# A change to a kernel

A Trainium2 kernel in Tile. Each change is traced through the code before it is run; then its result is given, and at the end why.

## The inputs

From the reference program:

~~~python
D_MODEL = 1024
BATCH = 1
SEQ = 1024
DEPTH = 2
N_MIXERS = 2
N_ATTN_LAYERS = (DEPTH + N_MIXERS - 1) // N_MIXERS
N_GMLP_LAYERS = DEPTH // N_MIXERS
HEAD_DIM = 64
N_HEADS = D_MODEL // HEAD_DIM
N_KV_HEADS = N_HEADS // 4
KV_GROUP = N_HEADS // N_KV_HEADS
Q_WIDTH = N_HEADS * HEAD_DIM
KV_WIDTH = N_KV_HEADS * HEAD_DIM
QKV_WIDTH = Q_WIDTH + 2 * KV_WIDTH
Q_BLOCK = 128
ROPE_THETA = 10000.0
ROPE_PAIRS_AXIS = HEAD_DIM // 4
GRID_W = 64
GMLP_FFN = 6 * D_MODEL
GMLP_HALF = GMLP_FFN // 2
GMLP_CHUNK = 128
GMLP_GROUPS = 16
GMLP_GROUP_WIDTH = GMLP_HALF // GMLP_GROUPS
MLP_HIDDEN = 4 * D_MODEL
N_MOD = 6
EPS = 1e-6
kernel_name = "hybrid_gqa_gmlp_adaln_encoder"
_drawn_inputs = setup_inputs
def setup_inputs(seed: int = 0) -> dict:
    key = jax.random.key(seed)
    ks = jax.random.split(key, 20)
    def nrm(k, shape, scale):
        return jax.random.normal(k, shape, jnp.float32) * scale
    return {
        "x": nrm(ks[0], (BATCH, SEQ, D_MODEL), 1.0),
        "c": nrm(ks[1], (BATCH, D_MODEL), 1.0),
        "ada_w": nrm(ks[2], (DEPTH, D_MODEL, N_MOD * D_MODEL), 0.5 * D_MODEL ** -0.5),
        "ada_b": nrm(ks[3], (DEPTH, N_MOD * D_MODEL), 0.01),
        "norm1_g": 1.0 + nrm(ks[4], (DEPTH, D_MODEL), 0.05),
        "norm2_g": 1.0 + nrm(ks[5], (DEPTH, D_MODEL), 0.05),
        "attn_w_qkv": nrm(ks[6], (N_ATTN_LAYERS, D_MODEL, QKV_WIDTH), D_MODEL ** -0.5),
        "attn_q_norm_g": 1.0 + nrm(ks[7], (N_ATTN_LAYERS, HEAD_DIM), 0.05),
        "attn_k_norm_g": 1.0 + nrm(ks[8], (N_ATTN_LAYERS, HEAD_DIM), 0.05),
        "attn_w_o": nrm(ks[9], (N_ATTN_LAYERS, Q_WIDTH, D_MODEL), Q_WIDTH ** -0.5),
        "gmlp_w_in": nrm(ks[10], (N_GMLP_LAYERS, D_MODEL, GMLP_FFN), D_MODEL ** -0.5),
        "gmlp_b_in": nrm(ks[11], (N_GMLP_LAYERS, GMLP_FFN), 0.01),
        "gmlp_ln_g": 1.0 + nrm(ks[12], (N_GMLP_LAYERS, GMLP_HALF), 0.05),
        "gmlp_ln_b": nrm(ks[13], (N_GMLP_LAYERS, GMLP_HALF), 0.01),
        "gmlp_w_s": nrm(ks[14], (N_GMLP_LAYERS, GMLP_GROUPS, GMLP_CHUNK, GMLP_CHUNK), GMLP_CHUNK ** -0.5),
        "gmlp_b_s": 1.0 + nrm(ks[15], (N_GMLP_LAYERS, GMLP_GROUPS, GMLP_CHUNK), 0.05),
        "gmlp_w_out": nrm(ks[16], (N_GMLP_LAYERS, GMLP_HALF, D_MODEL), GMLP_HALF ** -0.5),
        "mlp_w_in": nrm(ks[17], (DEPTH, D_MODEL, MLP_HIDDEN), D_MODEL ** -0.5),
        "mlp_w_out": nrm(ks[18], (DEPTH, MLP_HIDDEN, D_MODEL), MLP_HIDDEN ** -0.5),
    }
def setup_inputs(seed=0):
    import zlib
    import numpy as np
    out = dict(_drawn_inputs(seed))
    spreads = {}
    factors = {'norm1_g': 3.169,
     'attn_q_norm_g': 8.0,
     'attn_k_norm_g': 8.0,
     'gmlp_b_in': 8.0,
     'gmlp_ln_g': 5.684,
     'gmlp_ln_b': 48.039,
     'gmlp_b_s': 5.513}
    for name, (base, spread) in spreads.items():
        noise = np.random.default_rng([zlib.crc32(name.encode()), seed]).standard_normal(out[name].shape)
        drawn = base * np.exp(spread * noise) if base else spread * noise
        out[name] = __import__('jax').numpy.asarray(drawn.astype(out[name].dtype))
    for name, factor in factors.items():
        out[name] = (out[name] * factor).astype(out[name].dtype)
    return out
~~~

## The kernel

This version passes the check below.

~~~python
import math
from contextlib import ExitStack
import numpy as np
import concourse.bass as bass
import concourse.tile as tile
from concourse import mybir
from concourse._compat import with_exitstack
from concourse.masks import make_identity
F32 = mybir.dt.float32
F32R = mybir.dt.float32r
AF = mybir.ActivationFunctionType
ALU = mybir.AluOpType
AX = mybir.AxisListType
PSUM = bass.MemoryType.PSUM
P = 128
D = 1024
KT = 8
SEQ = 1024
HALF = 512
NH = 16
NKV = 4
HD = 64
EPS = 1e-6
CB = 512
INS = (
    "xT", "cond", "ada", "ada_b", "ng", "wqkv", "qkg", "wo", "wu", "wv", "bu", "bv",
    "lng", "lnb", "ws", "bs", "wgo", "wi", "wm", "rope", "sel",
)
@with_exitstack
def encoder_kernel(ctx: ExitStack, tc: tile.TileContext, t: dict, out: bass.AP):
    nc = tc.nc
    V, S, G, T = nc.vector, nc.scalar, nc.gpsimd, nc.tensor
    const = ctx.enter_context(tc.tile_pool(name="const", bufs=1))
    wpool = ctx.enter_context(tc.tile_pool(name="wpool", bufs=3))
    small = ctx.enter_context(tc.tile_pool(name="small", bufs=4))
    arena = ctx.enter_context(tc.tile_pool(name="arena", bufs=ARENA))
    uid = [0]
    def nm(s):
        uid[0] += 1
        return f"{s}_{uid[0]}"
    def pin(ins):
        tc.keep_in_program_order(ins)
    def slot(dt=F32, shape=(P, 512)):
        return arena.tile(list(shape), dt, tag="g", name=nm("g"))
    def f32(ap):
        return ap.bitcast(F32)
    ident = const.tile([P, P], F32, name="ident")
    make_identity(nc, ident)
    identr = const.tile([P, P], F32R, name="identr")
    V.tensor_copy(identr, ident)
    ones = const.tile([P, P], F32, name="ones")
    V.memset(ones, 1.0)
    epst = const.tile([P, 1], F32, name="epst")
    V.memset(epst, EPS)
    def load_w(src, shape, eng_hi, eng_lo, rpool=None):
        raw = (rpool or wpool).tile([P] + list(shape), F32, tag="wr", name=nm("wr"), bufs=None if rpool else RAW)
        nc.sync.dma_start(raw, src)
        hi = wpool.tile([P] + list(shape), F32R, tag="wh", name=nm("wh"))
        lo = wpool.tile([P] + list(shape), F32R, tag="wl", name=nm("wl"))
        if eng_hi is S:
            S.copy(hi, raw)
        else:
            eng_hi.tensor_copy(hi, raw)
        eng_lo.tensor_tensor(lo, raw, f32(hi), ALU.subtract)
        return hi, lo
    mod = const.tile([P, 2, 6, KT], F32, name="mod")
    adab = const.tile([P, 2, 6, KT], F32, name="adab")
    ng = const.tile([P, 2, 2, KT], F32, name="ng")
    amod = const.tile([P, 2, 2, KT], F32, name="amod")
    condb = const.tile([P, D], F32, name="condb")
    def mod_load(layer, j, k, rpool=None, pool_eng=False):
        raw = (rpool or wpool).tile([P, D], F32, tag="wr", name=nm("ada"), bufs=None if rpool else RAW)
        ld = nc.sync.dma_start(raw, t["ada"][layer, j * KT + k])
        if not rpool:
            pin(ld)
        acc = mod[:, layer, j, k : k + 1]
        if pool_eng:
            G.tensor_tensor(raw, raw, condb, ALU.mult)
            S.activation(raw, raw, AF.Identity, accum_out=acc)
            S.activation(acc, acc, AF.Identity, bias=adab[:, layer, j, k : k + 1])
        else:
            ins = V.scalar_tensor_tensor(raw, raw, 1.0, condb, ALU.mult, ALU.mult, accum_out=acc)
            if not rpool:
                pin(ins)
            V.tensor_tensor(acc, acc, adab[:, layer, j, k : k + 1], ALU.add)
    def mod_scale(layer, which, k):
        V.scalar_tensor_tensor(amod[:, layer, which, k : k + 1], mod[:, layer, 3 * which + 1, k : k + 1],
                               1.0, ng[:, layer, which, k : k + 1], ALU.add, ALU.mult)
    pending = [(0, j, k) for j in (2, 4, 3, 5) for k in range(KT)]
    pending += [(1, j, k) for j in (1, 0, 2, 4, 3, 5) for k in range(KT)]
    def mods(n, rpool=None):
        for _ in range(min(n, len(pending))):
            layer, j, k = pending.pop(0)
            mod_load(layer, j, k, rpool)
            if j in (1, 4):
                mod_scale(layer, j // 3, k)
    def rsqrt_small(ms, n):
        sd = small.tile([P, n], F32, tag="sd", name=nm("sd"))
        S.activation(sd, ms, AF.Sqrt)
        y = small.tile([P, n], F32, tag="y", name=nm("y"))
        V.reciprocal(y, sd)
        e = small.tile([P, n], F32, tag="e", name=nm("e"))
        V.tensor_tensor(e, y, y, ALU.mult)
        V.tensor_tensor(e, e, ms, ALU.mult)
        V.tensor_scalar(e, e, -0.5, 1.5, ALU.mult, ALU.add)
        r = small.tile([P, n], F32, tag="r", name=nm("r"))
        V.tensor_tensor(r, y, e, ALU.mult)
        return r
    def sq_sum(xt):
        acc = None
        for k in range(KT):
            sq = slot()
            S.activation(sq, xt[k], AF.Square)
            if acc is None:
                acc = sq
            else:
                V.tensor_tensor(acc, acc, sq, ALU.add)
        return acc
    def norm_rstd(acc, pp):
        ps = pp.tile([P, 4], F32, tag="mm", name=nm("ss"))
        for j in range(4):
            T.matmul(ps[:, j : j + 1], acc[:, j * P : (j + 1) * P], ones[:, 0:1], start=True, stop=True)
        ms = small.tile([P, 4], F32, tag="ms", name=nm("ms"))
        V.tensor_scalar(ms, ps, 1.0 / D, EPS, ALU.mult, ALU.add)
        r = rsqrt_small(ms, 4)
        dg = slot()
        for j in range(4):
            V.tensor_scalar_mul(dg[:, j * P : (j + 1) * P], ident, r[:, j : j + 1])
        ps = pp.tile([P, HALF], F32, tag="mm", name=nm("rb"))
        T.matmul(ps, ones, dg, start=True, stop=True)
        rb = slot()
        S.copy(rb, ps)
        return rb
    def norm_u(xk, layer, which, k, rb):
        u = slot()
        V.scalar_tensor_tensor(u, xk, amod[:, layer, which, k : k + 1], rb, ALU.mult, ALU.mult)
        return u
    def norm_hl(u, layer, which, k):
        sh = mod[:, layer, 3 * which, k : k + 1]
        hi = slot(F32R)
        S.activation(hi, u, AF.Identity, bias=sh)
        lo = slot(F32R)
        V.scalar_tensor_tensor(lo, u, sh, f32(hi), ALU.add, ALU.subtract)
        return hi, lo
    def norm(xt, layer, which, pp, acc=None):
        rb = norm_rstd(acc or sq_sum(xt), pp)
        us, hs = [], []
        for k in range(KT + 1):
            if k < KT:
                us.append(norm_u(xt[k], layer, which, k, rb))
            if k:
                hs.append(norm_hl(us[k - 1], layer, which, k - 1))
        return hs
    def load_x(hf):
        xs = []
        for k in range(KT):
            x_ = slot()
            nc.sync.dma_start(x_, t["xT"][k * P : (k + 1) * P, hf * HALF : (hf + 1) * HALF])
            xs.append(x_)
        return xs
    rowsum = const.tile([P, 8, NH], F32, name="rowsum")
    with ExitStack() as es:
        pp = es.enter_context(tc.tile_pool(name="ppq", bufs=8, space=PSUM))
        qraw = es.enter_context(tc.tile_pool(name="qraw", bufs=RAWQ))
        qn = {}
        kst = {}
        vt = {}
        def heads(ap, n):
            return ap[:, : n * HD].rearrange("p (h d) -> p h d", d=HD)
        def qk_rope(src, nh, i, tt):
            n = nh * HD
            dst, t2 = slot(), slot()
            ca = rt[i][0][:, tt * HD : (tt + 1) * HD].unsqueeze(1).broadcast_to([P, nh, HD])
            V.tensor_tensor(heads(dst, nh), heads(src, nh), ca, ALU.mult)
            xv, tv = heads(src, nh), heads(t2, nh)
            for a, b in ((0, 32), (32, 0)):
                sb = rt[i][1][:, tt * HD + a : tt * HD + a + 32].unsqueeze(1).broadcast_to([P, nh, 32])
                V.tensor_tensor(tv[:, :, a : a + 32], xv[:, :, b : b + 32], sb, ALU.mult)
            G.tensor_tensor(dst[:, :n], dst[:, :n], t2[:, :n], ALU.add)
            return dst
        def qkv_release(hf, cb, pss):
            n = 256 if cb == 0 else 512
            raws = []
            for j in range(4):
                raw = slot()
                S.copy(raw[:, :n], pss[j][:, :n])
                raws.append(raw)
                if cb == 0:
                    v_ = slot(F32R)
                    vv = v_.rearrange("p (g s d) -> p g s d", g=NKV, s=2)
                    pv = pss[j][:, 256:].rearrange("p (g d) -> p g d", g=NKV)
                    S.copy(vv[:, :, 0], pv)
                    V.tensor_tensor(vv[:, :, 1], pv, f32(vv[:, :, 0]), ALU.subtract)
                    vt[hf * 4 + j] = v_
            return raws
        def qkv_evac(hf, cb, raws):
            nh, i = (NKV, 1) if cb == 0 else (8, 0)
            n = nh * HD
            ss = small.tile([P, 4, nh], F32, tag="qss", name=nm("qss"))
            for j in range(4):
                sq = slot()
                S.activation(sq[:, :n], raws[j][:, :n], AF.Square)
                V.tensor_reduce(ss[:, j], heads(sq, nh), AX.X, ALU.add)
            ms = ss.rearrange("p a b -> p (a b)")
            V.tensor_scalar(ms, ms, 1.0 / HD, EPS, ALU.mult, ALU.add)
            r = rsqrt_small(ms, 4 * nh)
            kk = []
            def finish(j):
                dst = qk_rope(raws[j], nh, i, hf * 4 + j)
                G.tensor_tensor(heads(dst, nh), heads(dst, nh),
                                r[:, j * nh : (j + 1) * nh].unsqueeze(2).broadcast_to([P, nh, HD]), ALU.mult)
                return dst
            for j in range(4):
                if cb:
                    if hf and cb == 2:
                        deferred.append(lambda j=j: qn.update({(4 + j, 1): finish(j)}))
                    else:
                        qn[(hf * 4 + j, cb - 1)] = finish(j)
                    continue
                dst = finish(j)
                kh, kl = slot(F32R), slot(F32R)
                src = heads(dst, NKV).unsqueeze(2).broadcast_to([P, NKV, 2, HD])
                hv = kh.rearrange("p (g s d) -> p g s d", g=NKV, s=2)
                S.copy(hv, src)
                V.tensor_tensor(kl.rearrange("p (g s d) -> p g s d", g=NKV, s=2), src, f32(hv), ALU.subtract)
                kk.append((kh, kl))
            if cb == 0:
                kstacks(hf, kk)
        def kstacks(hf, kk):
            for g in range(NKV):
                for s in range(2):
                    pt = pp.tile([P, 512], F32R, tag="mm", name=nm("kt"))
                    for j in range(4):
                        T.transpose(pt[:, j * P : (j + 1) * P], kk[j][s][:, g * P : (g + 1) * P], identr)
                    d_ = slot(F32R)
                    S.copy(d_, f32(pt))
                    kst[(g, hf, s)] = d_
        def qkv_mm(hf, cbs, get_h):
            ps = {cb: [pp.tile([P, 512], F32, tag="mm", name=nm("qkv")) for j in range(4)] for cb in cbs}
            for kp in range(4):
                hp = get_h(kp)
                for cb in cbs:
                    wh, wl = load_w(t["wqkv"][cb, kp], (2, CB), S, G, qraw)
                    for i in range(2):
                        k = 2 * kp + i
                        for j in range(4):
                            p_ = ps[cb][j]
                            hh = hp[i][0][:, j * P : (j + 1) * P]
                            hl = hp[i][1][:, j * P : (j + 1) * P]
                            T.matmul(p_, hh, wh[:, i], start=k == 0, stop=False)
                            T.matmul(p_, hh, wl[:, i], start=False, stop=False)
                            T.matmul(p_, hl, wh[:, i], start=False, stop=k == KT - 1)
            return [ps[cb] for cb in cbs]
        deferred = []
        xs = load_x(0)
        nc.sync.dma_start(condb, t["cond"].broadcast_to([P, D]))
        acc0 = sq_sum(xs)
        S.activation(condb, condb, AF.Silu)
        for l in range(2):
            nc.sync.dma_start(adab[:, l], t["ada_b"][l])
            nc.sync.dma_start(ng[:, l], t["ng"][l])
        rb = norm_rstd(acc0, pp)
        hs = []
        xs1 = []
        def first_h(kp):
            us = []
            for k in (2 * kp, 2 * kp + 1):
                mod_load(0, 1, k, qraw)
                mod_scale(0, 0, k)
                mod_load(0, 0, k, qraw, True)
            for k in (2 * kp, 2 * kp + 1):
                us.append(norm_u(xs[k], 0, 0, k, rb))
            for i in range(2):
                hs.append(norm_hl(us[i], 0, 0, 2 * kp + i))
            if kp == 2:
                xs1.extend(load_x(1))
            return hs[2 * kp : 2 * kp + 2]
        pk, pq = qkv_mm(0, (0, 1), first_h)
        acc1 = sq_sum(xs1)
        rk = qkv_release(0, 0, pk)
        cs = [slot(), slot()]
        nc.sync.dma_start(cs[0], t["rope"][0])
        nc.sync.dma_start(cs[1], t["rope"][1])
        gb = slot()
        for i in range(2):
            for s in range(2):
                nc.sync.dma_start(gb[:, (2 * i + s) * HD : (2 * i + s + 1) * HD],
                                  t["qkg"][i, s : s + 1].broadcast_to([P, HD]))
        rt = []
        for i in range(2):
            row = []
            for s in range(2):
                r_ = slot()
                g_ = gb[:, (2 * i + s) * HD : (2 * i + s + 1) * HD]
                V.scalar_tensor_tensor(
                    r_.rearrange("p (a d) -> p a d", d=HD),
                    cs[s].rearrange("p (a d) -> p a d", d=HD),
                    0.125 if i == 0 else 1.0,
                    g_.unsqueeze(1).broadcast_to([P, 8, HD]), ALU.mult, ALU.mult)
                row.append(r_)
            rt.append(row)
        hs1 = norm(xs1, 0, 0, pp, acc1)
        rq = qkv_release(0, 1, pq)
        (ps,) = qkv_mm(0, (2,), lambda kp: hs[2 * kp : 2 * kp + 2])
        qkv_evac(0, 0, rk)
        qkv_evac(0, 1, rq)
        rq = qkv_release(0, 2, ps)
        (ps,) = qkv_mm(1, (0,), lambda kp: hs1[2 * kp : 2 * kp + 2])
        qkv_evac(0, 2, rq)
        rk = qkv_release(1, 0, ps)
        (ps,) = qkv_mm(1, (1,), lambda kp: hs1[2 * kp : 2 * kp + 2])
        qkv_evac(1, 0, rk)
        rq = qkv_release(1, 1, ps)
        (ps,) = qkv_mm(1, (2,), lambda kp: hs1[2 * kp : 2 * kp + 2])
        qkv_evac(1, 1, rq)
        rq = qkv_release(1, 2, ps)
        qkv_evac(1, 2, rq)
        del hs, hs1, xs, xs1, rb, ps, pk, pq, rk, rq, acc1
    ot = {}
    with ExitStack() as es:
        ppool = es.enter_context(tc.tile_pool(name="ppool", bufs=PBUFS))
        ps_s = es.enter_context(tc.tile_pool(name="ps_s", bufs=2, space=PSUM))
        ps_t = es.enter_context(tc.tile_pool(name="ps_t", bufs=TB, space=PSUM))
        ps_o = es.enter_context(tc.tile_pool(name="ps_o", bufs=OB, space=PSUM))
        def q_stage(qq, g):
            qh = []
            for j in range(2):
                q_ = qn[(2 * qq + j, g // 2)]
                src = q_[:, (g % 2) * 256 : (g % 2) * 256 + 256].rearrange("p (h d) -> p h d", h=4)
                d_ = slot(F32R)
                dv = d_.rearrange("p (h s d) -> p h s d", h=4, s=2)
                V.tensor_copy(dv[:, :, 0], src)
                V.tensor_tensor(dv[:, :, 1], src, f32(dv[:, :, 0]), ALU.subtract)
                qh.append(d_)
            return qh
        def q_trans(qh):
            qst = []
            for hp in range(2):
                pt = ps_t.tile([P, 512], F32R, tag="t", name=nm("qt"))
                for h in range(2):
                    for j in range(2):
                        pin(T.transpose(pt[:, (2 * h + j) * P : (2 * h + j + 1) * P],
                                        qh[j][:, (2 * hp + h) * P : (2 * hp + h + 1) * P], identr))
                d_ = slot(F32R)
                S.copy(d_, f32(pt))
                qst.append(d_)
            return qst
        class Unit:
            pass
        def s_stage(u, j):
            ps = ps_s.tile([P, SEQ], F32, tag="s", name=nm("s"))
            lhs = u.qst[u.h4 // 2][:, ((u.h4 % 2) * 2 + j) * P : ((u.h4 % 2) * 2 + j + 1) * P]
            for sh in range(2):
                for s in range(2):
                    pin(T.matmul(ps[:, sh * 512 : (sh + 1) * 512], lhs, kst[(u.g, sh, s)],
                                 start=s == 0, stop=s == 1))
            mx = small.tile([P, 1], F32, tag="mx", name=nm("mx"))
            pin(V.tensor_reduce(mx, ps, AX.X, ALU.max, negate=True))
            u.s.append((ps, mx))
        def e_stage(u, j):
            ps, mx = u.s[j]
            p_ = ppool.tile([P, SEQ], F32, tag="p", name=nm("p"))
            pin(S.activation(p_, ps, AF.Exp, bias=mx,
                             accum_out=rowsum[:, 2 * u.qq + j, u.head : u.head + 1]))
            u.p.append(p_)
        def t_stage(u, sp):
            pt = ps_t.tile([P, 512], F32, tag="t", name=nm("t"))
            for s in range(2):
                for j in range(2):
                    pin(T.transpose(pt[:, (2 * s + j) * P : (2 * s + j + 1) * P],
                                    u.p[j][:, (2 * sp + s) * P : (2 * sp + s + 1) * P], ident))
            pf = slot()
            pin(S.copy(pf, pt))
            u.t.append(pf)
        def h_stage(u, sp):
            pf = u.t[sp]
            hi, lo = slot(F32R), slot(F32R)
            pin(V.tensor_copy(hi, pf))
            e = V if sp in DVE_LO else G
            pin(e.tensor_tensor(lo, pf, f32(hi), ALU.subtract))
            u.pt.append((hi, lo))
        def v_stage(u, sp):
            if sp == 0:
                u.po = ps_o.tile([P, 256], F32, tag="o", name=nm("o"))
            hi, lo = u.pt[sp]
            for s in range(2):
                st = 2 * sp + s
                for part, src in ((0, hi), (1, lo)):
                    pin(T.matmul(u.po, vt[st][:, u.g * P : (u.g + 1) * P], src[:, s * 256 : (s + 1) * 256],
                                 start=st == 0 and part == 0, stop=st == 7 and part == 1))
            if sp < 3:
                return
            dt, hf = u.head // 2, u.qq // 2
            if (dt, hf) not in ot:
                ot[(dt, hf)] = slot()
            a = (u.head % 2) * 64
            b = 64 - a
            dst = ot[(dt, hf)][a : a + 64, (u.qq % 2) * 256 : (u.qq % 2) * 256 + 256]
            pin(S.copy(dst, u.po[b : b + 64]))
            u.fin = (dst, u.po[a : a + 64])
        def f_stage(u, _):
            dst, src = u.fin
            pin(V.tensor_tensor(dst, src, dst, ALU.add))
        stages = dict(s=s_stage, e=e_stage, t=t_stage, h=h_stage, v=v_stage, f=f_stage)
        units = []
        for qq in range(4):
            for g in range(NKV):
                for h4 in range(4):
                    u = Unit()
                    u.qq, u.g, u.h4, u.head = qq, g, h4, 4 * g + h4
                    u.s, u.p, u.t, u.pt = [], [], [], []
                    units.append(u)
        nu = len(units)
        nxt = q_trans(q_stage(0, 0))
        for i in range(nu + 2):
            u0 = units[i] if i < nu else None
            u1 = units[i - 1] if 0 < i <= nu else None
            u2 = units[i - 2] if i > 1 else None
            if u0:
                if i % 4 == 0:
                    qst = nxt
                u0.qst = qst
            for op in ORDER.split():
                f, w, j = op[0], int(op[1]), int(op[2])
                u = (u0, u1, u2)[w]
                if u:
                    stages[f](u, j)
            if i % 4 == 1 and i + 3 < nu:
                qh = q_stage(units[i + 3].qq, units[i + 3].g)
            if i % 4 == 2 and i + 2 < nu:
                nxt = q_trans(qh)
            if deferred:
                deferred.pop(0)()
            elif i % 2:
                mods(1)
        del qn, kst, vt
    pp = ctx.enter_context(tc.tile_pool(name="pp", bufs=8, space=PSUM))
    adar = ctx.enter_context(tc.tile_pool(name="adar", bufs=2))
    x = [None, None]
    def bank(s="mm"):
        return pp.tile([P, 512], F32, tag="mm", name=nm(s))
    sel = [slot(F32R, (32, 512)), slot(F32R, (32, 512))]
    for i in range(2):
        raw = slot(F32, (32, 512))
        nc.sync.dma_start(raw, t["sel"][:, i * 512 : (i + 1) * 512])
        V.tensor_copy(sel[i], raw)
    def wo_half(hf):
        ri = small.tile([P, 4, NH], F32, tag="ri", name=nm("ri"), bufs=1)
        V.reciprocal(ri, rowsum[:, 4 * hf : 4 * hf + 4])
        rs = small.tile([P, 4, 2, NH], F32R, tag="rs", name=nm("rs"), bufs=1)
        V.tensor_copy(rs[:, :, 0], ri)
        V.tensor_tensor(rs[:, :, 1], ri, f32(rs[:, :, 0]), ALU.subtract)
        pt = pp.tile([32, 512], F32R, tag="mm", name=nm("rt"))
        for j in range(4):
            T.transpose(pt[:, j * P : (j + 1) * P], rs[:, j].rearrange("p s h -> p (s h)"), identr)
        rT = slot(F32R, (32, 512))
        S.copy(rT, f32(pt))
        on = []
        for dt in range(8):
            pb = bank("bc")
            T.matmul(pb, sel[dt // 4][:, (dt % 4) * P : (dt % 4 + 1) * P], rT, start=True, stop=True)
            o_ = ot[(dt, hf)]
            V.tensor_tensor(o_, o_, pb, ALU.mult)
            hi, lo = slot(F32R), slot(F32R)
            S.copy(hi, o_)
            V.tensor_tensor(lo, o_, f32(hi), ALU.subtract)
            on.append((hi, lo))
        xs = load_x(hf)
        for m in range(KT):
            wh, wl = load_w(t["wo"][m], (KT, P), S, G)
            ps = bank("wo")
            for k in range(KT):
                T.matmul(ps, wh[:, k], on[k][0], start=k == 0, stop=False)
                T.matmul(ps, wh[:, k], on[k][1], start=False, stop=False)
                T.matmul(ps, wl[:, k], on[k][0], start=False, stop=k == KT - 1)
            V.scalar_tensor_tensor(xs[m], ps, mod[:, 0, 2, m : m + 1], xs[m], ALU.mult, ALU.add)
        x[hf] = xs
    def mlp_evac(ps):
        r = slot()
        S.activation(r, ps, AF.Relu)
        hi, lo = slot(F32R), slot(F32R)
        S.activation(hi, r, AF.Square)
        V.tensor_tensor(r, r, r, ALU.mult)
        V.tensor_tensor(lo, r, f32(hi), ALU.subtract)
        return hi, lo
    def mlp_in(layer, m, hs, hid, halves):
        mods(2, adar)
        wh, wl = load_w(t["wi"][layer, m], (KT, P), S, G)
        ps = {hf: bank("in") for hf in halves}
        for k in range(KT):
            for hf in halves:
                T.matmul(ps[hf], wh[:, k], hs[hf][k][0], start=k == 0, stop=False)
                T.matmul(ps[hf], wh[:, k], hs[hf][k][1], start=False, stop=False)
            for hf in halves:
                T.matmul(ps[hf], wl[:, k], hs[hf][k][0], start=False, stop=k == KT - 1)
        for hf in halves:
            hid[(m, hf)] = mlp_evac(ps[hf])
    def out_block(wsrc, g, hid, b, halves, done=None):
        for mp in range(4):
            wh, wl = load_w(wsrc[b, mp], (2, 4, P), S, G)
            for i in range(2):
                m = 2 * mp + i
                ps = {hf: bank("out") for hf in halves}
                for kt in range(4):
                    for hf in halves:
                        hi, lo = hid[(4 * b + kt, hf)]
                        T.matmul(ps[hf], wh[:, i, kt], hi, start=kt == 0, stop=False)
                        T.matmul(ps[hf], wh[:, i, kt], lo, start=False, stop=False)
                    for hf in halves:
                        hi, lo = hid[(4 * b + kt, hf)]
                        T.matmul(ps[hf], wl[:, i, kt], hi, start=False, stop=kt == 3)
                for hf in halves:
                    V.scalar_tensor_tensor(x[hf][m], ps[hf], g[:, m : m + 1], x[hf][m], ALU.mult, ALU.add)
                    if done:
                        done(hf, m)
    def mlp(layer, hA, normB, tail, done=None):
        hs = {0: hA}
        hid = {}
        for m in range(4):
            mlp_in(layer, m, hs, hid, (0,))
        hs[1] = normB()
        for m in range(4):
            mlp_in(layer, m, hs, hid, (1,))
        for b in range(1, 8):
            mlp_in(layer, 4 * b, hs, hid, (0, 1))
            out_block(t["wm"][layer], mod[:, layer, 5], hid, b - 1, (0, 1))
            for m in range(4 * b + 1, 4 * b + 4):
                mlp_in(layer, m, hs, hid, (0, 1))
        out_block(t["wm"][layer], mod[:, layer, 5], hid, 7, (0,), done)
        r = tail()
        out_block(t["wm"][layer], mod[:, layer, 5], hid, 7, (1,), done)
        return r
    wo_half(0)
    hA = norm(x[0], 0, 1, pp)
    wo_half(1)
    bu = const.tile([P, 24], F32, name="bu")
    lng = const.tile([P, 24], F32, name="lng")
    lnb = const.tile([P, 24], F32, name="lnb")
    nc.sync.dma_start(bu, t["bu"])
    nc.sync.dma_start(lng, t["lng"])
    nc.sync.dma_start(lnb, t["lnb"])
    def mlp0_tail():
        return norm(x[0], 1, 0, pp)
    def mlp0_normB():
        return norm(x[1], 0, 1, pp)
    hA = mlp(0, hA, mlp0_normB, mlp0_tail)
    pieces = {}
    for ct in range(24):
        i, r = divmod(ct, 3)
        if r == 0:
            pieces[ct] = ((2 * i, 0, P),)
        elif r == 1:
            pieces[ct] = ((2 * i, 0, 64), (2 * i + 1, 64, 64))
        else:
            pieces[ct] = ((2 * i + 1, 0, P),)
    ws = []
    bt = [slot() for _ in range(6)]
    def gmlp_consts():
        for i in range(4):
            w_ = slot()
            nc.sync.dma_start(w_, t["ws"][:, i * 512 : (i + 1) * 512])
            ws.append(w_)
        for i in range(4):
            ps = bank("rs")
            T.matmul(ps, ones, ws[i], start=True, stop=True)
            bb = slot()
            nc.sync.dma_start(bb, t["bs"][:, i * 512 : (i + 1) * 512].broadcast_to([P, 512]))
            for ct in range(24):
                for g, a, n in pieces[ct]:
                    if g // 4 == i:
                        V.scalar_tensor_tensor(
                            bt[ct // 4][a : a + n, (ct % 4) * P : (ct % 4 + 1) * P],
                            ps[a : a + n, (g % 4) * P : (g % 4 + 1) * P], lnb[a : a + n, ct : ct + 1],
                            bb[a : a + n, (g % 4) * P : (g % 4 + 1) * P], ALU.mult, ALU.add)
    def gmlp_half(hf, hs):
        st = small.tile([P, 4, 6, 6], F32, tag="st", name=nm("st"), bufs=2)
        vs = []
        for cb in range(6):
            ps = [bank("v") for _ in range(4)]
            bvt = slot()
            nc.sync.dma_start(bvt, t["bv"][:, cb * CB : (cb + 1) * CB].broadcast_to([P, CB]))
            for kp in range(4):
                wh, wl = load_w(t["wv"][cb, kp], (2, CB), S, G)
                for i in range(2):
                    k = 2 * kp + i
                    for j in range(4):
                        hh = hs[k][0][:, j * P : (j + 1) * P]
                        hl = hs[k][1][:, j * P : (j + 1) * P]
                        T.matmul(ps[j], hh, wh[:, i], start=k == 0, stop=False)
                        T.matmul(ps[j], hh, wl[:, i], start=False, stop=False)
                        T.matmul(ps[j], hl, wh[:, i], start=False, stop=k == KT - 1)
            row = []
            for j in range(4):
                v_ = slot()
                V.tensor_tensor(v_, ps[j], bvt, ALU.add)
                S.activation(v_, v_, AF.Gelu)
                V.bn_stats(st[:, j, cb], v_)
                row.append(v_)
            vs.append(row)
        mv = small.tile([P, 4, 2], F32, tag="mv", name=nm("mv"), bufs=2)
        for j in range(4):
            V.bn_aggr(mv[:, j], st[:, j].rearrange("p a b -> p (a b)"))
        ms = small.tile([P, 4], F32, tag="ms", name=nm("ms"))
        V.tensor_scalar(ms, mv[:, :, 1], EPS, None, ALU.add)
        r = rsqrt_small(ms, 4)
        nmr = small.tile([P, 4], F32, tag="nmr", name=nm("nmr"))
        V.scalar_tensor_tensor(nmr, mv[:, :, 0], -1.0, r, ALU.mult, ALU.mult)
        for cb in range(6):
            for j in range(4):
                V.tensor_scalar(vs[cb][j], vs[cb][j], r[:, j : j + 1], nmr[:, j : j + 1], ALU.mult, ALU.add)
        us = {}
        uv = {}
        def u_block(b):
            for ct in range(4 * b, 4 * b + 4):
                wh, wl = load_w(t["wu"][ct], (KT, P), S, G)
                ps = bank("u")
                for k in range(KT):
                    T.matmul(ps, wh[:, k], hs[k][0], start=k == 0, stop=False)
                    T.matmul(ps, wh[:, k], hs[k][1], start=False, stop=False)
                    T.matmul(ps, wl[:, k], hs[k][0], start=False, stop=k == KT - 1)
                u_ = slot()
                S.activation(u_, ps, AF.Gelu, bias=bu[:, ct : ct + 1])
                us[ct] = u_
        def mix_block(b):
            for ct in range(4 * b, 4 * b + 4):
                ps = bank("mix")
                c0 = (ct % 4) * P
                for j in range(4):
                    for g, a, n in pieces[ct]:
                        T.matmul(ps[a : a + n, j * P : (j + 1) * P], vs[b][j][:, c0 + a : c0 + a + n],
                                 ws[g // 4][:, (g % 4) * P : (g % 4 + 1) * P], start=True, stop=True)
                w_ = slot()
                V.scalar_tensor_tensor(
                    w_.rearrange("p (n q) -> p n q", n=4), ps.rearrange("p (n q) -> p n q", n=4),
                    lng[:, ct : ct + 1],
                    bt[ct // 4][:, c0 : c0 + P].unsqueeze(1).broadcast_to([P, 4, P]), ALU.mult, ALU.add)
                V.tensor_tensor(w_, w_, us.pop(ct), ALU.mult)
                hi, lo = slot(F32R), slot(F32R)
                S.copy(hi, w_)
                V.tensor_tensor(lo, w_, f32(hi), ALU.subtract)
                uv[(ct, hf)] = (hi, lo)
        u_block(0)
        for b in range(6):
            mix_block(b)
            if b < 5:
                u_block(b + 1)
            out_block(t["wgo"], mod[:, 1, 2], uv, b, (hf,))
    gmlp_consts()
    gmlp_half(0, hA)
    hB = norm(x[1], 1, 0, pp)
    gmlp_half(1, hB)
    hA = norm(x[0], 1, 1, pp)
    def store(hf, m):
        nc.sync.dma_start(out[m * P : (m + 1) * P, hf * HALF : (hf + 1) * HALF], x[hf][m])
    mlp(1, hA, lambda: norm(x[1], 1, 1, pp), lambda: None, store)
ARENA = 73
PBUFS = 4
RAW = 2
RAWQ = 4
DVE_LO = ()
TB = 3
OB = 1
ORDER = "s00 t10 t11 h10 e00 s01 h11 v20 v21 t12 e01 v22 v23 h12 t13 f20 h13"
def _pack(inp):
    a = {k: np.ascontiguousarray(v) for k, v in inp.items()}
    t = {}
    t["xT"] = a["x"][0].T
    t["cond"] = a["c"]
    t["ada"] = a["ada_w"].transpose(0, 2, 1).reshape(2, 48, P, D)
    t["ada_b"] = a["ada_b"].reshape(2, 6, KT, P).transpose(0, 3, 1, 2)
    t["ng"] = np.stack([a["norm1_g"], a["norm2_g"]], 1).reshape(2, 2, KT, P).transpose(0, 3, 1, 2)
    perm = np.concatenate([np.arange(0, HD, 2), np.arange(1, HD, 2)])
    hp = (np.arange(20)[:, None] * HD + perm[None]).reshape(-1)
    w = a["attn_w_qkv"][0]
    wq, wk, wv = w[:, hp[:1024]], w[:, hp[1024:1280]], w[:, 1280:]
    w = np.concatenate([wk, wv, wq], 1)
    t["wqkv"] = w.reshape(4, 2, P, 3, CB).transpose(3, 0, 2, 1, 4)
    sw = np.concatenate([perm[32:], perm[:32]])
    gq, gk = a["attn_q_norm_g"][0], a["attn_k_norm_g"][0]
    t["qkg"] = np.stack([np.stack([gq[perm], gq[sw]]), np.stack([gk[perm], gk[sw]])])
    t["wo"] = a["attn_w_o"][0].reshape(KT, P, KT, P).transpose(2, 1, 0, 3)
    gw = a["gmlp_w_in"][0]
    t["wu"] = gw[:, :3072].reshape(KT, P, 24, P).transpose(2, 1, 0, 3)
    t["wv"] = gw[:, 3072:].reshape(4, 2, P, 6, CB).transpose(3, 0, 2, 1, 4)
    t["bu"] = a["gmlp_b_in"][0, :3072].reshape(24, P).T
    t["bv"] = a["gmlp_b_in"][:, 3072:]
    t["lng"] = a["gmlp_ln_g"][0].reshape(24, P).T
    t["lnb"] = a["gmlp_ln_b"][0].reshape(24, P).T
    t["ws"] = a["gmlp_w_s"][0].transpose(2, 0, 1).reshape(P, 2048)
    t["bs"] = a["gmlp_b_s"].reshape(1, 2048)
    t["wgo"] = a["gmlp_w_out"][0].reshape(6, 4, P, 4, 2, P).transpose(0, 3, 2, 4, 1, 5)
    t["wi"] = a["mlp_w_in"].reshape(2, KT, P, 32, P).transpose(0, 3, 2, 1, 4)
    t["wm"] = a["mlp_w_out"].reshape(2, 8, 4, P, 4, 2, P).transpose(0, 1, 4, 3, 5, 2, 6)
    pos = np.arange(SEQ)
    row = (pos // 64 - 8).astype(np.float32)
    col = (pos % 64 - 32).astype(np.float32)
    inv = (10000.0 ** (-np.arange(16, dtype=np.float32) / np.float32(16))).astype(np.float32)
    ang = np.concatenate([row[:, None] * inv, col[:, None] * inv], -1).astype(np.float64)
    cos, sin = np.cos(ang), np.sin(ang)
    rope = np.stack([np.concatenate([cos, cos], -1), np.concatenate([-sin, sin], -1)]).astype(np.float32)
    t["rope"] = rope.reshape(2, 8, P, HD).transpose(0, 2, 1, 3).reshape(2, P, 512)
    sel = np.zeros((32, KT, P), np.float32)
    for dt in range(KT):
        for m in range(P):
            sel[2 * dt + m // 64, dt, m] = 1.0
            sel[16 + 2 * dt + m // 64, dt, m] = 1.0
    t["sel"] = sel.reshape(32, KT * P)
    return {k: np.ascontiguousarray(t[k]) for k in INS}
def kernel(**inputs):
    import concourse.bacc as _bacc
    from concourse.bass_utils import run_bass_kernel_spmd as _run
    t = _pack({k: np.asarray(v) for k, v in inputs.items()})
    nc = _bacc.Bacc("TRN2", target_bir_lowering=False, num_devices=1)
    arrays, aps = {}, {}
    for k, v in t.items():
        arrays[f"in_{k}_dram"] = v
        aps[k] = nc.dram_tensor(f"in_{k}_dram", v.shape, mybir.dt.from_np(v.dtype), kind="ExternalInput").ap()
    out = nc.dram_tensor("out_0_dram", (D, SEQ), F32, kind="ExternalOutput").ap()
    with tile.TileContext(nc) as tc:
        encoder_kernel(tc, aps, out)
    r = _run(nc, [arrays], core_ids=[0])
    got = r.results[0]["out_0_dram"]
    return np.ascontiguousarray(np.asarray(got).T)[None]
~~~

## The check

Each version is built for the chip and then run in the instruction-level simulator with its race detector on. The run must end, and the outputs must be finite and agree with the reference within bounds. A version can fail by a data race, a semaphore race, a deadlock, NaN or inf, wrong values, a read of memory that it has not written, or a refusal by the build. The simulator fills memory that was never written with NaN and refuses most reads of bytes that still belong to an earlier tile. Tile gives a tile its slot at its first write; tiles of one tag take their slots in the order in which the code first writes them, while other ready work may be reordered; a deadlock over slots is found when the kernel is built. The race detector takes semaphore waits and drains, with what follows from them, as order. Queue order serves between TensorE's matmuls and transposes, except in the row-tile case below; on another engine it does not order a compute instruction's write after an earlier compute instruction's read, whatever the distance. It also counts as data races, when nothing orders them, two engines on one PSUM bank and 32-partition quadrant, reads included; two matmuls from different row tiles of one tiling mode into one bank and quadrant; and two Pool instructions in which different Q7 cores both read or both write the same 16 partitions, the cores being counted from each operand's start partition. A wait on an engine's compute instruction covers its earlier compute instructions. Most reads of SBUF or PSUM bytes last written under another tensor's name are refused, padding included.

## Change 1, to the kernel above

~~~diff
--- before.py
+++ after.py
@@ -52,16 +52,49 @@
     V.memset(ones, 1.0)
     epst = const.tile([P, 1], F32, name="epst")
     V.memset(epst, EPS)
-    def load_w(src, shape, eng_hi, eng_lo, rpool=None):
-        raw = (rpool or wpool).tile([P] + list(shape), F32, tag="wr", name=nm("wr"), bufs=None if rpool else RAW)
+    kv, kw = (2, CB), (KT, P)
+    plan = [(("wqkv", cb, kp), kv) for kp in range(4) for cb in (0, 1)]
+    plan += [(("wqkv", cb, kp), kv) for cb in (2, 0, 1, 2) for kp in range(4)]
+    plan += [(("wo", m), kw) for _ in range(2) for m in range(KT)]
+    def plan_mlp(l):
+        p = [(("wi", l, m), kw) for _ in range(2) for m in range(4)]
+        for b in range(1, 8):
+            p += [(("wi", l, 4 * b), kw)]
+            p += [(("wm", l, b - 1, mp), (2, 4, P)) for mp in range(4)]
+            p += [(("wi", l, m), kw) for m in range(4 * b + 1, 4 * b + 4)]
+        return p + [(("wm", l, 7, mp), (2, 4, P)) for _ in range(2) for mp in range(4)]
+    plan += plan_mlp(0)
+    for _ in range(2):
+        plan += [(("wv", cb, kp), kv) for cb in range(6) for kp in range(4)]
+        plan += [(("wu", ct), kw) for ct in range(4)]
+        for b in range(6):
+            if b < 5:
+                plan += [(("wu", ct), kw) for ct in range(4 * b + 4, 4 * b + 8)]
+            plan += [(("wgo", b, mp), (2, 4, P)) for mp in range(4)]
+    plan += plan_mlp(1)
+    issued = []
+    def issue_w():
+        key, shape = plan[len(issued)]
+        rpool = qraw if key[0] == "wqkv" else wpool
+        raw = rpool.tile([P] + list(shape), F32, tag="wr", name=nm("wr"), bufs=RAWQ if rpool is qraw else RAW)
+        src = t[key[0]]
+        for i in key[1:]:
+            src = src[i]
         nc.sync.dma_start(raw, src)
         hi = wpool.tile([P] + list(shape), F32R, tag="wh", name=nm("wh"))
         lo = wpool.tile([P] + list(shape), F32R, tag="wl", name=nm("wl"))
-        if eng_hi is S:
-            S.copy(hi, raw)
-        else:
-            eng_hi.tensor_copy(hi, raw)
-        eng_lo.tensor_tensor(lo, raw, f32(hi), ALU.subtract)
+        S.copy(hi, raw)
+        G.tensor_tensor(lo, raw, f32(hi), ALU.subtract)
+        issued.append((key, hi, lo))
+    used = [0]
+    def load_w(*key):
+        i = used[0]
+        used[0] += 1
+        while len(issued) < min(i + 1 + AHEAD, len(plan)):
+            issue_w()
+        k, hi, lo = issued[i]
+        issued[i] = None
+        assert k == key, (k, key)
         return hi, lo
     mod = const.tile([P, 2, 6, KT], F32, name="mod")
     adab = const.tile([P, 2, 6, KT], F32, name="adab")
@@ -142,8 +175,8 @@
         lo = slot(F32R)
         V.scalar_tensor_tensor(lo, u, sh, f32(hi), ALU.add, ALU.subtract)
         return hi, lo
-    def norm(xt, layer, which, pp, acc=None):
-        rb = norm_rstd(acc or sq_sum(xt), pp)
+    def norm(xt, layer, which, rb=None):
+        rb = rb or norm_rstd(sq_sum(xt), pp)
         us, hs = [], []
         for k in range(KT + 1):
             if k < KT:
@@ -224,8 +257,7 @@
                 S.copy(hv, src)
                 V.tensor_tensor(kl.rearrange("p (g s d) -> p g s d", g=NKV, s=2), src, f32(hv), ALU.subtract)
                 kk.append((kh, kl))
-            if cb == 0:
-                kstacks(hf, kk)
+            return kk
         def kstacks(hf, kk):
             for g in range(NKV):
                 for s in range(2):
@@ -235,12 +267,14 @@
                     d_ = slot(F32R)
                     S.copy(d_, f32(pt))
                     kst[(g, hf, s)] = d_
-        def qkv_mm(hf, cbs, get_h):
+        def qkv_mm(hf, cbs, get_h, hooks=None):
             ps = {cb: [pp.tile([P, 512], F32, tag="mm", name=nm("qkv")) for j in range(4)] for cb in cbs}
             for kp in range(4):
+                if hooks and kp in hooks:
+                    hooks[kp]()
                 hp = get_h(kp)
                 for cb in cbs:
-                    wh, wl = load_w(t["wqkv"][cb, kp], (2, CB), S, G, qraw)
+                    wh, wl = load_w("wqkv", cb, kp)
                     for i in range(2):
                         k = 2 * kp + i
                         for j in range(4):
@@ -275,9 +309,19 @@
             if kp == 2:
                 xs1.extend(load_x(1))
             return hs[2 * kp : 2 * kp + 2]
+        st = {}
+        def get0(kp):
+            return hs[2 * kp : 2 * kp + 2]
+        def get1(kp):
+            return hs1[2 * kp : 2 * kp + 2]
+        def hook_norm1():
+            st["rb"] = norm_rstd(acc1, pp)
+            st["rq"] = qkv_release(0, 1, pq)
         pk, pq = qkv_mm(0, (0, 1), first_h)
         acc1 = sq_sum(xs1)
         rk = qkv_release(0, 0, pk)
+        (ps,) = qkv_mm(0, (2,), get0, {1: hook_norm1})
+        hs1 = norm(xs1, 0, 0, st["rb"])
         cs = [slot(), slot()]
         nc.sync.dma_start(cs[0], t["rope"][0])
         nc.sync.dma_start(cs[1], t["rope"][1])
@@ -299,23 +343,20 @@
                     g_.unsqueeze(1).broadcast_to([P, 8, HD]), ALU.mult, ALU.mult)
                 row.append(r_)
             rt.append(row)
-        hs1 = norm(xs1, 0, 0, pp, acc1)
-        rq = qkv_release(0, 1, pq)
-        (ps,) = qkv_mm(0, (2,), lambda kp: hs[2 * kp : 2 * kp + 2])
-        qkv_evac(0, 0, rk)
-        qkv_evac(0, 1, rq)
-        rq = qkv_release(0, 2, ps)
-        (ps,) = qkv_mm(1, (0,), lambda kp: hs1[2 * kp : 2 * kp + 2])
-        qkv_evac(0, 2, rq)
+        kk = qkv_evac(0, 0, rk)
+        rq2 = qkv_release(0, 2, ps)
+        (ps,) = qkv_mm(1, (0,), get1, {2: lambda: kstacks(0, kk)})
+        qkv_evac(0, 1, st["rq"])
         rk = qkv_release(1, 0, ps)
-        (ps,) = qkv_mm(1, (1,), lambda kp: hs1[2 * kp : 2 * kp + 2])
-        qkv_evac(1, 0, rk)
+        (ps,) = qkv_mm(1, (1,), get1)
+        kk1 = qkv_evac(1, 0, rk)
+        qkv_evac(0, 2, rq2)
         rq = qkv_release(1, 1, ps)
-        (ps,) = qkv_mm(1, (2,), lambda kp: hs1[2 * kp : 2 * kp + 2])
+        (ps,) = qkv_mm(1, (2,), get1, {2: lambda: kstacks(1, kk1)})
         qkv_evac(1, 1, rq)
         rq = qkv_release(1, 2, ps)
         qkv_evac(1, 2, rq)
-        del hs, hs1, xs, xs1, rb, ps, pk, pq, rk, rq, acc1
+        del hs, hs1, xs, xs1, rb, ps, pk, pq, rk, rq, rq2, kk, kk1, acc0, acc1, st
     ot = {}
     with ExitStack() as es:
         ppool = es.enter_context(tc.tile_pool(name="ppool", bufs=PBUFS))
@@ -467,7 +508,7 @@
             on.append((hi, lo))
         xs = load_x(hf)
         for m in range(KT):
-            wh, wl = load_w(t["wo"][m], (KT, P), S, G)
+            wh, wl = load_w("wo", m)
             ps = bank("wo")
             for k in range(KT):
                 T.matmul(ps, wh[:, k], on[k][0], start=k == 0, stop=False)
@@ -485,7 +526,7 @@
         return hi, lo
     def mlp_in(layer, m, hs, hid, halves):
         mods(2, adar)
-        wh, wl = load_w(t["wi"][layer, m], (KT, P), S, G)
+        wh, wl = load_w("wi", layer, m)
         ps = {hf: bank("in") for hf in halves}
         for k in range(KT):
             for hf in halves:
@@ -497,7 +538,7 @@
             hid[(m, hf)] = mlp_evac(ps[hf])
     def out_block(wsrc, g, hid, b, halves, done=None):
         for mp in range(4):
-            wh, wl = load_w(wsrc[b, mp], (2, 4, P), S, G)
+            wh, wl = load_w(*wsrc, b, mp)
             for i in range(2):
                 m = 2 * mp + i
                 ps = {hf: bank("out") for hf in halves}
@@ -523,15 +564,15 @@
             mlp_in(layer, m, hs, hid, (1,))
         for b in range(1, 8):
             mlp_in(layer, 4 * b, hs, hid, (0, 1))
-            out_block(t["wm"][layer], mod[:, layer, 5], hid, b - 1, (0, 1))
+            out_block(("wm", layer), mod[:, layer, 5], hid, b - 1, (0, 1))
             for m in range(4 * b + 1, 4 * b + 4):
                 mlp_in(layer, m, hs, hid, (0, 1))
-        out_block(t["wm"][layer], mod[:, layer, 5], hid, 7, (0,), done)
+        out_block(("wm", layer), mod[:, layer, 5], hid, 7, (0,), done)
         r = tail()
-        out_block(t["wm"][layer], mod[:, layer, 5], hid, 7, (1,), done)
+        out_block(("wm", layer), mod[:, layer, 5], hid, 7, (1,), done)
         return r
     wo_half(0)
-    hA = norm(x[0], 0, 1, pp)
+    hA = norm(x[0], 0, 1)
     wo_half(1)
     bu = const.tile([P, 24], F32, name="bu")
     lng = const.tile([P, 24], F32, name="lng")
@@ -540,9 +581,9 @@
     nc.sync.dma_start(lng, t["lng"])
     nc.sync.dma_start(lnb, t["lnb"])
     def mlp0_tail():
-        return norm(x[0], 1, 0, pp)
+        return norm(x[0], 1, 0)
     def mlp0_normB():
-        return norm(x[1], 0, 1, pp)
+        return norm(x[1], 0, 1)
     hA = mlp(0, hA, mlp0_normB, mlp0_tail)
     pieces = {}
     for ct in range(24):
@@ -580,7 +621,7 @@
             bvt = slot()
             nc.sync.dma_start(bvt, t["bv"][:, cb * CB : (cb + 1) * CB].broadcast_to([P, CB]))
             for kp in range(4):
-                wh, wl = load_w(t["wv"][cb, kp], (2, CB), S, G)
+                wh, wl = load_w("wv", cb, kp)
                 for i in range(2):
                     k = 2 * kp + i
                     for j in range(4):
@@ -612,7 +653,7 @@
         uv = {}
         def u_block(b):
             for ct in range(4 * b, 4 * b + 4):
-                wh, wl = load_w(t["wu"][ct], (KT, P), S, G)
+                wh, wl = load_w("wu", ct)
                 ps = bank("u")
                 for k in range(KT):
                     T.matmul(ps, wh[:, k], hs[k][0], start=k == 0, stop=False)
@@ -644,19 +685,20 @@
             mix_block(b)
             if b < 5:
                 u_block(b + 1)
-            out_block(t["wgo"], mod[:, 1, 2], uv, b, (hf,))
+            out_block(("wgo",), mod[:, 1, 2], uv, b, (hf,))
     gmlp_consts()
     gmlp_half(0, hA)
-    hB = norm(x[1], 1, 0, pp)
+    hB = norm(x[1], 1, 0)
     gmlp_half(1, hB)
-    hA = norm(x[0], 1, 1, pp)
+    hA = norm(x[0], 1, 1)
     def store(hf, m):
         nc.sync.dma_start(out[m * P : (m + 1) * P, hf * HALF : (hf + 1) * HALF], x[hf][m])
-    mlp(1, hA, lambda: norm(x[1], 1, 1, pp), lambda: None, store)
+    mlp(1, hA, lambda: norm(x[1], 1, 1), lambda: None, store)
 ARENA = 73
 PBUFS = 4
 RAW = 2
 RAWQ = 4
+AHEAD = 2
 DVE_LO = ()
 TB = 3
 OB = 1
~~~

### Trace

**Step 1. The hunks in order.**
- `load_w` becomes a lookup into `plan`; `issue_w` writes tags `wr` (qraw or wpool), `wh`, `wl` (wpool, bufs 3) up to `AHEAD` = 2 entries early.
- `norm` loses its `pp` parameter and takes an optional `rb`.
- `qkv_evac` returns `kk`; `kstacks` is called from hooks.
- `qkv_mm` gains `hooks`, run before `get_h(kp)`.
- `hook_norm1` runs `norm_rstd` and `qkv_release(0, 1, pq)` inside `qkv_mm(0, (2,))`: tag `mm` of `ppq` (8 banks), arena tag `g` (73 slots).
- Evacuations are reordered; `rq2` and `kk1` live longer.
- Call sites take keys; `AHEAD = 2`.

**Step 2. Does `plan` match the calls?** wqkv: 8 entries (kp outer, cb 0,1), then cb 2, 0, 1, 2, as the five `qkv_mm` calls run: indices 0–23. `wo` 0–7 twice: 24–39. `mlp`: wi 0–3 twice, then wi 4b, wm b-1, wi 4b+1..4b+3, then wm 7 twice. gMLP: wv, wu 0–3, then per b the next `u_block` before `out_block`. `assert k == key` holds throughout. `src = t[key[0]]` indexed step by step reaches the same [P, ...] slice. The last qraw issue (index 23) happens at i=21, inside the `ExitStack`.

**Step 3. Names.** `norm` now reads `pp` of `encoder_kernel`; in the first phase it gets `st["rb"]`, and later `pp` is the second pool. `rb or ...` tests a tile's truth value; `__bool__` of a tile is not printed. The `del` names variables that nested functions capture, which Python 3 allows. `deferred` lambdas use `raws`, `r`, `rt`, none deleted.

**Step 4. `wh`/`wl` slots.** `load_w` for i issues i+2, so i, i+1, i+2 are live: exactly 3. Entry i+2 needs entry i-1 released by its matmuls, which are already written. Indices 24 and 25 (`wo` 0, 1) are issued at i=22, 23 and sit through attention; after 23 is released they hold 2 of 3 `wh` slots. Their raws use wpool `wr` with `RAW` = 2 and are freed by `S.copy(hi, raw)` and the G subtract once 21 and 22 release, so attention's `mods(1)` finds `wr` slots. Index 26 needs 23 released: done. No cycle on these tags.

**Step 5. PSUM tag `mm`, in order of first write.** `ss`, `rb` (freed early), pk 4, pq 4: 8 live. `qkv_release(0, 0, pk)` frees 4; the cb 2 tiles are first written at kp 0: 8 live again (pq + ps). At kp 1, `norm_rstd` writes `ss` first: a ninth tile. It waits for a pq bank. The reader is `S.copy(raw[:, :n], pss[j][:, :n])`, written later in the code but dependent only on pq's matmuls and an arena slot. Its `raw` is tag `g`, and that tag's order matters: in `norm_rstd`, `dg = slot()` and `rb = slot()` are written before the four raws of `qkv_release(0, 1, pq)`.

**Step 6. Is that a cycle?** Follow it:
- `T.matmul(ps[:, j : j + 1], acc...)` into `ss` needs a free `mm` slot.
- The live tiles are pq[0..3] and the cb 2 ps[0..3].
- pq[j] is released only after `S.copy(raw, pss[j])`, the first write of a `g` tile.
- Tiles of tag `g` are first written in code order, so that raw comes after `dg` and `rb`.
- `dg` is first written by `V.tensor_scalar_mul(dg[...], ident, r[:, j : j + 1])`; `r` comes from `ms`, which comes from `V.tensor_scalar(ms, ps, ...)` reading `ss`.

So pq cannot be freed before `ss` is written. The other exit is the cb 2 tiles. Their matmuls for kp 1–3 need weights 9, 10, 11 (`wh`/`wl`, not tag `g`) and `hs`, already written, so they may run ahead of the blocked `ss` matmuls. But their release needs `rq2 = qkv_release(0, 2, ps)`, whose `raw = slot()` tiles are also tag `g` and come later still, after `hs1`, `cs`, `rt` and the first evacuation. All eight banks therefore wait on `g` tiles ordered behind `dg`, and `dg` waits on a bank. The cycle is closed.

**Step 7. Recount of step 5 for a spare bank.** `ppq` has `bufs=8`, each tile padded to one bank, and the Trainium skill, page "PSUM — Partial Sum Buffer", gives 8 banks per partition. Could a pk slot stay unused when `ss` arrives? `ss` is first written after the four cb 2 tiles in code: kp 0, i 0, j 0–3 each start with `start=k == 0`, before the hook at kp 1. Same tag, so code order binds: those four take all the freed pk slots. In the passing version `norm(xs1, ...)` ran right after `qkv_release(0, 0, pk)`, with only pq live and 4 banks free; the moved call is what removes them. The count stands at 8 live plus one request.

**Step 8. The `kstacks` hooks.** In `qkv_mm(1, (0,))` at kp 2: the cb 2 tiles were released by `rq2`, written before the hook; 4 live, 4 free, eight `kt` tiles rotate, each freed by `S.copy(d_, f32(pt))` in order. In `qkv_mm(1, (2,))`: `qkv_release(1, 1, ps)` precedes it, same count. `kk` and `kk1` are written by `qkv_evac` before each hook. Both close.

**Step 9. Arena pressure, briefly.** At `hs1`: hs 16 (until cb 2's matmuls end), rk 4, vt 4, rq 4, xs1 8, rb 1, us up to 8, hs1 16: about 61, under 73. Later: hs1 16, vt 8, kst 8, rt 4, qn 8, kk1 8, rq2 4, rq 4, plus temporaries near 8: about 68, tight but not shown to overflow. `rt` is built before the first `qkv_evac`, so its reads have writers. Pool sizes are unchanged, so no space sum is needed.

**Step 10. Weighing.** Plan order, names and weight slots close. The cycle of steps 5–7 rests only on printed lines and the rule that tiles of one tag are first written in code order: `ss` needs a ninth `mm` bank, the banks are freed by `g` tiles queued behind `dg`, and `dg` needs `ss`. It holds on every schedule and is met during scheduling, before any run, so it ranks above the possible arena tightness. A Python error at `rb or` would come earlier, but no printed line shows one. The forecast is a deadlock over slots found at build.

Verdict before the run: it deadlocks (chance of passing: 7 in 100).

### Result

The version deadlocked.

~~~text
DeadlockException: Deadlock detected!
Tile ss_135_642 (needed by I-643, InstMatmult from kernel.py::155) is waiting for a slot of tag 'mm' of pool 'ppq' (bufs=8); all of that tag's slots are held by qkv_128_608, qkv_129_609, qkv_130_610, qkv_131_611, qkv_30_165, qkv_31_166, qkv_32_167, qkv_33_168.
Tile wh_225_943 (needed by I-945, InstTensorCopy from kernel.py::86) is waiting for a slot of tag 'wh' of pool 'wpool' (bufs=3); all of that tag's slots are held by wh_152_708, wh_155_738, wh_222_913.
Tile wr_281_1193 (needed by I-1194, InstDMACopy from kernel.py::83) is waiting for a slot of tag 'wr' of pool 'qraw' (bufs=4); all of that tag's slots are held by wr_224_941, wr_243_1027, wr_246_1057, wr_278_1163.
If the tiles on a line above must be live at the same time, raise bufs= for their tag or give some of them another tag.
  line 761, in kernel: with tile.TileContext(nc) as tc:
~~~

## Trying a fix

Steps 5 to 7 found this fault: ss_135 is the ninth `mm` request, qkv_30 to qkv_33 are pq, and qkv_128 to qkv_131 are cb 2. The waits of wh_225 and wr_281 follow from it. The repair writes pq's releasing copies before `ss`.

~~~diff
--- before.py
+++ after.py
@@ -316,6 +316,6 @@
             return hs1[2 * kp : 2 * kp + 2]
         def hook_norm1():
+            st["rq"] = qkv_release(0, 1, pq)
             st["rb"] = norm_rstd(acc1, pp)
-            st["rq"] = qkv_release(0, 1, pq)
         pk, pq = qkv_mm(0, (0, 1), first_h)
         acc1 = sq_sum(xs1)
~~~

The four raws now precede `dg` in tag `g`, so copying pq needs no `ss` and frees four banks before `ss` asks. Taking four arena slots earlier brings at most about 39 live there, and the later peak is at most about 64 of 73. The `wh` count stays at three of three. The remaining risk is a race or fault that the deadlock hid; the counts leave that small. Chance of passing: 88 in 100.

The patched version passed the check.

The pass confirms that with `pq`'s copies first the whole order is found, and that no race or further slot fault was hidden behind it; the patched version was not run on a chip. The patch cures the fault for the check and keeps the hook at kp 1. It gives up only the early place of `dg` and `rb` in tag `g`. Calling `norm_rstd` before the cb 2 tiles would also find free banks, but it would give up the place at kp 1.

## Why change 1 failed

The deciding rule is the one the check states: tiles of one tag are first written in code order, so a copy that would free a bank cannot overtake an earlier `g` tile. Before the change, `norm_rstd` ran inside `norm`, after `qkv_release(0, 0, pk)` and before any cb 2 tile, with only `pq` live and 4 banks free.

On a chip. The build stops while the instructions are being ordered, so no program exists and nothing reaches a chip.

The trace in hindsight. Steps 5 and 6 decided it, and step 7's recount stands. Its remark that `norm(xs1, ...)` ran right after `qkv_release(0, 0, pk)` is not exact: the `cs`, `gb` and `rt` tiles are built between the two, but they take no `mm` bank, so the 4 free banks hold.

One count is false. Step 9 lists "vt 8, kst 8, rt 4, qn 8, kk1 8, rq2 4, rq 4" with hs1 16 as live together. In code order `qn` holds 4 while `rq2` is live, since `qkv_evac(0, 2, rq2)` makes the other four, and `rq` is written only after `rq2` is consumed. The largest count of that stretch is lower than the 68 of step 9: even with all of hs1 kept through the second `kstacks`, hs1 16, vt 8, kst growing to 16, rt 4, qn 8, kk1 8 and rq 4 make at most 64 in all. The patched version passed with that order and `ARENA = 73`.

Step 3 left open whether testing a tile's truth value raises an error. The passing version already made such a test in `acc or sq_sum(xt)` with `acc1`, and the build got past `rb or` to scheduling, so it raises none.

To carry over. When a call that takes a PSUM tile is moved, into an open accumulation or elsewhere, count the live tiles of that tag at the new place. If all slots are held, check that the instruction freeing one does not first-write a tile queued, by tag order, behind a tile that depends on the waiting one.
